# A change to a kernel

A Trainium2 kernel in Tile. Each change is traced through the code before it is run; then its result is given, and at the end why.

## The inputs

From the reference program:

~~~python
D_MODEL = 1024
BATCH = 1
SEQ = 2048
DEPTH = 1
DEC_BATCH = 8
DEC_SEQ = 4
PAST_LEN = 16384
PAGE_SIZE = 128
D_MIX = D_MODEL
W_A = D_MIX // 2
W_B = D_MIX - W_A
H_A = 8
HD_A = W_A // H_A
CONV_W = 4
LRU_C = 8.0
S5_GROUP = 16
G_B = W_B // S5_GROUP
N_S5 = 64
D_FF = 4 * D_MODEL
ALPHA = (2.0 * DEPTH) ** 0.25
BETA = (8.0 * DEPTH) ** -0.25
LN_EPS = 1e-5
kernel_name = "hymba_rglru_s5_deepnorm_adaln_step"
~~~

The reference program's inputs, by name, type and shape:

~~~text
x_prompt: float32 [1, 2048, 1024]
x_sample: float32 [8, 4, 1024]
state_conv: float32 [1, 8, 3, 512]
state_rglru_h: float32 [1, 8, 512]
state_s5_re: float32 [1, 8, 32, 64]
state_s5_im: float32 [1, 8, 32, 64]
c_prompt: float32 [1, 1024]
c_sample: float32 [8, 1024]
ada_w: float32 [1, 1024, 6144]
ada_b: float32 [1, 6144]
in_proj: float32 [1, 1024, 1536]
conv_w: float32 [1, 4, 512]
conv_b: float32 [1, 512]
rg_wr: float32 [1, 8, 64, 64]
rg_br: float32 [1, 8, 64]
rg_wi: float32 [1, 8, 64, 64]
rg_bi: float32 [1, 8, 64]
rg_lam: float32 [1, 512]
s5_a_re: float32 [1, 32, 64]
s5_a_im: float32 [1, 32, 64]
s5_log_dt: float32 [1, 32]
s5_b_re: float32 [1, 32, 64, 16]
s5_b_im: float32 [1, 32, 64, 16]
s5_c_re: float32 [1, 32, 16, 64]
s5_c_im: float32 [1, 32, 16, 64]
s5_d: float32 [1, 32, 16]
glu_w: float32 [1, 512, 512]
glu_b: float32 [1, 512]
out_proj: float32 [1, 1024, 1024]
ln1_g: float32 [1, 1024]
ln1_b: float32 [1, 1024]
mlp_w1: float32 [1, 1024, 4096]
mlp_b1: float32 [1, 4096]
mlp_w2: float32 [1, 4096, 1024]
mlp_b2: float32 [1, 1024]
ln2_g: float32 [1, 1024]
ln2_b: float32 [1, 1024]
~~~

## The kernel

This version passes the check below. Parts that the changes do not touch are left out, as marked.

~~~python
import math
from contextlib import ExitStack
import concourse.bass as bass
import concourse.tile as tile
from concourse import mybir
from concourse.masks import make_identity
from concourse._compat import with_exitstack
F32 = mybir.dt.float32
F32R = mybir.dt.float32r
I32 = mybir.dt.int32
AF = mybir.ActivationFunctionType
ALU = mybir.AluOpType
PSUM = bass.MemoryType.PSUM
DRAM = bass.MemoryType.DRAM
P = 128
D = 1024
KD = D // P
TP = 2048
NS, JS = 8, 4
TS = NS * JS
T = TP + TS
FF = 4096
G, NST, KC = 32, 64, 16
L = 8
NCH = TP // L
NC2 = NCH + 2 * NS
ALPHA = 2.0 ** 0.25
EPS = 1e-5
MAGIC = 12582912.0
@with_exitstack
def trunk(ctx: ExitStack, tc: tile.TileContext, *args):
# ... lines 32 to 35 left out
    V, S, Q, PE, SP = nc.vector, nc.scalar, nc.gpsimd, nc.tensor, nc.sync
    def tt(eng, out, in0, in1, op):
        return eng.tensor_tensor(out=out, in0=in0, in1=in1, op=op)
    def mul(eng, out, x, y):
        return tt(eng, out, x, y, ALU.mult)
    def add(eng, out, x, y):
        return tt(eng, out, x, y, ALU.add)
    def sub(eng, out, x, y):
        return tt(eng, out, x, y, ALU.subtract)
    def ts(eng, out, in0, s1, s2=None, op0=ALU.mult, op1=ALU.add):
        if s2 is None:
            eng.tensor_scalar(out, in0, s1, None, op0)
        else:
            eng.tensor_scalar(out, in0, s1, s2, op0, op1)
    def stt(out, in0, s, in1, op0=ALU.mult, op1=ALU.add):
        return V.scalar_tensor_tensor(out, in0, s, in1, op0, op1)
    def act(out, in_, f, **kw):
        return S.activation(out, in_, f, **kw).ins
    def f32(ap):
        return ap.bitcast(F32)
    def after_all(firsts, thens):
        for x in thens:
            for y in firsts:
                tc.add_manual_dep(x, y.name, mybir.DependencyInfo(mybir.DependencyClass.NoSync,
                                                                  mybir.DependencyReason.DATA), reason="table order")
    def split(hi, lo, src, eng):
        act(hi, src, AF.Copy)
        return sub(eng, lo, src, f32(hi))
    cst = ctx.enter_context(tc.tile_pool(name="cst", bufs=1))
    dr = ctx.enter_context(tc.tile_pool(name="dr", bufs=1, space=DRAM))
    def ctile(shape, nm, dt=F32):
        return cst.tile(shape, dt, tag=nm, name=nm)
    def dtile(shape, nm):
        return dr.tile(shape, F32, tag=nm, name=nm)
    Hd = dtile([KD, P, T], "Hd")
    Ud = dtile([4, L, P, NC2], "Ud")
    Yd = dtile([4, L, P, NC2], "Yd")
    Gd = dtile([4, P, T], "Gd")
    Xd = dtile([4, P, T], "Xd")
    Nd = dtile([KD, P, T], "Nd")
    Od = {g: dtile([4, 4, P, 704], f"Od{g}") for g in (1, 2)}
    Cd = dtile([2, 2, KD, P, 348], "Cd")
    BCd = dtile([4, P, 2, 8, P], "BCd")
    Td = dtile([240, 512], "Td")
    ident = ctile([P, P], "ident")
    make_identity(nc, ident)
    rowsA = [("ada_b", 48)]
    rowsB = [("mlp_b1", 32), ("conv_w", 16), ("conv_b", 4), ("rg_br", 4), ("rg_bi", 4), ("rg_lam", 4), ("glu_b", 4),
             ("mlp_b2", 8), ("ln1_g", 8), ("ln1_b", 8)]
    vec = {}
    mods = ctile([P, 48, 9], "mods")
    sc1p = ctile([P, KD, 9], "sc1p")
    cT = ctile([P, KD, 32], "cT")
    V.memset(cT, 0.0)
    sel = ctile([P, 2, 9], "sel")
    for n in range(2):
        add(V, sel[:, n, :], ident[:, 64 * n:64 * n + 9], ident[:, 64 * n + 32:64 * n + 41])
    ada_w = a["ada_w"][0]
    SH1, SC1, G1, SH2, SC2, G2 = [mods[:, 8 * i:8 * i + 8, :] for i in range(6)]
    xp = a["x_prompt"][0]
    xs = a["x_sample"].rearrange("s j d -> (s j) d")
    inw = a["in_proj"][0]
    xst = {}
    def rpool(name, bufs=1):
        return tc.tile_pool(name=name, bufs=bufs, side="right", reuse_waits="tile")
    def lpool(name, bufs=1):
        return tc.tile_pool(name=name, bufs=bufs, reuse_waits="tile")
    def bank(name, bufs=1):
        return tc.tile_pool(name=name, bufs=bufs, space=PSUM, reuse_waits="tile")
    psum = ctx.enter_context(bank("ps"))
    def ptile(shape, tag, nm):
        return psum.tile(shape, F32, tag=tag, name=nm, bufs=2)
    rp = ctx.enter_context(lpool("rp"))
    def raw_tile(nm):
        return rp.tile([P, D], F32, tag="raw", name=nm, bufs=3)
# ... lines 111 to 115 left out
    def wslot(nm, which, pool, bufs=5):
        return pool.tile([P, D], F32R, tag="w" + which, name=which + nm, bufs=bufs)
    def wpair(nm, src, eng, pool, view=None, scale=None, after_ins=None, hi_on_v=False):
        raw = stage[0]("r" + nm)
        with tc.issue_after(after_ins) if after_ins is not None else ExitStack():
            last_pair[0] = SP.dma_start(raw if view is None else view(raw), src).ins
        wh, wl = wslot(nm, "h", pool), wslot(nm, "l", pool)
        if scale is None:
            if hi_on_v:
                V.tensor_copy(wh, raw)
                sub(eng, wl, raw, f32(wh))
            else:
                split(wh, wl, raw, eng)
        else:
            ts(V, wh, raw, scale)
            stt(wl, raw, scale, f32(wh), ALU.mult, ALU.subtract)
        return wh, wl
    def by_k(t):
        return t.rearrange("p (k c) -> p k c", k=KD)
    def ada_load(sec, k, t):
        last_pair[0] = SP.dma_start(t, ada_w[k * P:(k + 1) * P, sec * D:(sec + 1) * D]).ins
        return t
    def ada_mm(pa, k, ws):
        for e, w in enumerate(ws):
            for n in range(2):
                q = 64 * n + 32 * e
                PE.matmul(pa[q:q + 32, :], cT[:, k + e, :], w[:, n * 512:n * 512 + 512], start=(k == 0),
                          stop=(k == KD - 2), tile_position=(0, q))
    def ada_fin(pa, sec):
        sb = raw_tile(f"adasb{sec}")[:, 0:512]
        V.tensor_copy(sb, pa)
        pm = ptile([P, 4, 2, 9], "C", f"pm{sec}")
        for k in range(4):
            PE.matmul(pm[:, k, :], sb[:, k * P:k * P + P], sel, start=True, stop=True)
        add(V, mods[:, sec * 8:sec * 8 + 8, :].rearrange("p (n k) s -> p k n s", n=2), pm,
            vec["ada_b"][:, sec * 8:sec * 8 + 8].rearrange("p (n k) -> p k n", n=2).unsqueeze(3).to_broadcast([P, 4, 2, 9]))
    def load_w(m, eng, pool, after_ins=None):
        wh, wl = wpair(f"win{m}", inw[:, m * P:m * P + P].rearrange("(k p) c -> p k c", p=P), eng, pool, by_k,
                       after_ins=after_ins)
        return by_k(wh), by_k(wl)
    RAW_GATE = (6, 7)
    GLU_BANKS, OUT_BANKS = "AB", "DB"
    def small(nm, n=4):
        return ctile([P, n], nm)
# ... lines 160 to 166 left out
    def rg_consts():
        z = small("z")
        ez = small("ez")
        s0 = small("s0")
        s1 = small("s1")
        lam = vec["rg_lam"]
        ts(V, z, lam, -1.0, None, ALU.mult)
# ... lines 174 to 177 left out
        mul(V, s0, s0, ez)
        mul(V, s1, s0, s0)
        acc = small("spacc")
        ts(V, acc, s1, 2.0 / 19.0, 2.0 / 17.0)
        for d in (15, 13, 11, 9, 7, 5, 3, 1):
            mul(V, acc, acc, s1)
            ts(V, acc, acc, 2.0 / d, None, ALU.add)
        mul(V, acc, acc, s0)
# ... lines 186 to 189 left out
    def rg_tile(rg, nm, tag, dt=F32, bufs=1, w=288):
        return rg.tile([P, 4, w], dt, tag=tag, name=nm, bufs=bufs)
    def rg_weights(rg):
        wgh = rg.tile([P, 2, 4, P], F32R, tag="wgh", name="wgh")
        wgl = rg.tile([P, 2, 4, P], F32R, tag="wgl", name="wgl")
        wgr = rg.tile([P, 2, 4, P], F32, tag="xc", name="wgr", bufs=2)
        Q.memset(wgr, 0.0)
        for g, key in enumerate(("rg_wr", "rg_wi")):
# ... lines 198 to 201 left out
        sct = rg.tile([24, 512], F32, tag="rr", name="sct")
        SP.dma_start(sct, a["state_conv"][0].rearrange("s w f -> (s w) f"))
        sht = rg.tile([8, 512], F32, tag="gi", name="sht")
# ... lines 205 to 209 left out
        xas = rg.tile([P, 4, NS, 7], F32, tag="xas", name="xas")
        V.tensor_copy(xas[:, :, :, 0:3], pst[:, :, 0:24].rearrange("p f (s w) -> p f s w", w=3))
        h0s = rg.tile([P, 4, NS], F32, tag="h0s", name="h0s")
        V.tensor_copy(h0s, pst[:, :, 24:32])
        rgs.update(wgh=wgh, wgl=wgl, xas=xas, h0s=h0s, h=None)
    def rg_conv(rg, pi):
        last = pi == 7
# ... lines 217 to 243 left out
    def rg_gates(rg, pi):
# ... lines 245 to 259 left out
        if pi:
            after_all(rgs[pi - 1]["root"], sig)
        b.update(rr=rr, gi=gi, th=th, sig=sig)
    def rg_scan(rg, pi):
        b = rgs[pi]
# ... lines 265 to 280 left out
        if last:
            a0 = rr[:, :, npr:n].rearrange("p f (s j) -> p f s j", j=JS)[:, :, :, 0]
            b0 = gi[:, :, npr:n].rearrange("p f (s j) -> p f s j", j=JS)[:, :, :, 0]
            t8 = rg.tile([P, 4, NS], F32, tag="t8", name="t8")
# ... lines 285 to 290 left out
        hp = rg.tile([P, 4], F32, tag="hp", name=f"hp{pi}", bufs=2)
# ... lines 292 to 298 left out
        yh = pool.tile([P, 4, 288], F32R, tag="yah", name=f"yah{pi}")
        yl = pool.tile([P, 4, 288], F32R, tag="yal", name=f"yal{pi}")
        split(yh[:, :, :n], yl[:, :, :n], gt[:, :, :n], Q)
        b["ya"] = (yh, yl)
    with lpool("ab") as ab:
        def halves(nm):
            return [(ab.tile([P, 4, 288], F32R, tag="hh", name=f"{nm}h{q}", bufs=4),
                     ab.tile([P, 4, 288], F32R, tag="hl", name=f"{nm}l{q}", bufs=4)) for q in range(2)]
        def proj(w, hs, nt, nm):
            wh, wl = w
            acc = ptile([P, 288], "A", nm)
            for k in range(KD):
                hh, hl = hs[k // 4]
                kk = k % 4
                PE.matmul(acc[:, :nt], wh[:, k, :], hh[:, kk, :nt], start=(k == 0), stop=False)
                PE.matmul(acc[:, :nt], wh[:, k, :], hl[:, kk, :nt], start=False, stop=False)
                PE.matmul(acc[:, :nt], wl[:, k, :], hh[:, kk, :nt], start=False, stop=(k == KD - 1))
            return acc
        def piece(hb):
            return hb * 256, 256 + (TS if hb == 7 else 0)
        u_out = {}
        WX = V, Q, Q, Q
        XB, WB = 4, 4
        def load_x(hb):
            xst[hb] = []
            for i in range(2):
                x = f32(wslot(f"x{hb}_{i}", "lh"[i], wpb))
                with tc.issue_after(u_out[hb - XB] if hb > 4 else last_pair[0]):
                    last_pair[0] = SP.dma_start(x, xp[hb * 256 + i * P:hb * 256 + i * P + P, :]).ins
                xst[hb].append(x)
        def make_h(hb):
            t0, nt = piece(hb)
            hfs = [ab.tile([P, 4, 288], F32, tag="hf", name=f"hf{hb}_{q}", bufs=2) for q in range(2)]
# ... lines 332 to 375 left out
        BARE = 2
        free = iter(["hh", "hl"] * 4)
        def early_tile(nm):
            return ab.tile([P, 4, 288], F32, tag=next(free), name=nm, bufs=4).rearrange("p f t -> p (f t)")[:, 0:D]
# ... lines 380 to 390 left out
        for nm, rows in (("A", rowsA), ("B", rowsB)):
            n = sum(r for _, r in rows)
            rt = ab.tile([P, 4, 288], F32, tag="hf", name="rt" + nm, bufs=2)[:, 0, 0:P]
# ... lines 394 to 399 left out
        def ada_early(sec, tile_):
            pa = ptile([P, 512], "D", f"pa{sec}")
            for k in range(0, KD, 2):
                ada_mm(pa, k, [ada_load(sec, k + e, tile_(f"ada{sec}_{k + e}")) for e in range(2)])
                for _ in range(2):
                    if vjobs:
                        S.dma_start(*vjobs.pop(0))
            return pa
        def vec_fin(nm):
            rt, rows, n = vec.pop(nm)
            ps = ptile([P, P], "C", "vps" + nm)
            PE.transpose(ps[:, :n], rt[:n, :], ident[:n, :n])
            vt = ctile([P, n], "vec" + nm)
            V.tensor_copy(vt, ps[:, :n])
            o = 0
            for key, r in rows:
                vec[key] = vt[:, o:o + r]
                o += r
# ... lines 418 to 435 left out
        def put_u(hb, m, xb, shift=None):
            ncc = 32 + (16 if hb == 7 else 0)
            if shift is not None:
                ts(V, xb[:, :, 0:32], xb[:, :, 0:32], shift, None, ALU.add)
            u_out[hb] = SP.dma_start(Ud[m, :, :, hb * 32:hb * 32 + ncc].rearrange("j p c -> p j c"), xb[:, :, :ncc]).ins
        for hb in range(8):
# ... lines 442 to 449 left out
            for m in range(4):
# ... lines 451 to 456 left out
                else:
                    xb = ab.tile([P, L, 48], F32, tag="stg", name=f"xb{hb}_{m}", bufs=4)
# ... lines 459 to 463 left out
                if hb >= BARE:
                    put_u(hb, m, xb)
            if not hb:
                ada_fin(pa0, 0)
                rg_consts()
        pair, s5_fin = s5r
        def load_h(hb):
            t0, nt = piece(hb)
            hs = halves(f"b{hb}")
            for q in range(2):
                hh, hl = hs[q]
                hf = ab.tile([P, 4, 288], F32, tag="hf", name=f"hg{hb}_{q}", bufs=2)
# ... lines 476 to 491 left out
        RG_AT = 5
        PAIR_U = [2.0 * i for i in range(16)] + [99]
        for hb in range(8):
# ... lines 495 to 503 left out
                gate_ps[0] = lambda nm: ptile([P, 512], "B", nm)
# ... lines 505 to 511 left out
            for m in range(8):
# ... lines 513 to 517 left out
                st = ab.tile([P, 384], F32, tag="stg", name=f"st{hb}_{m}", bufs=4)
# ... lines 519 to 525 left out
                        pa = ptile([P, 512], "D", f"pa{sec}")
# ... lines 527 to 532 left out
    AG = ctile([P, KD], "AG")
    AB = ctile([P, KD, 9], "AB")
# ... lines 535 to 545 left out
    def rstd_of(pool, mv, nm, np_):
        r = pool.tile([P, 1], F32, tag="rstd", name=nm, bufs=2)[:np_]
        v = pool.tile([P, 1], F32, tag="rvar", name=nm + "v", bufs=2)[:np_]
        t = pool.tile([P, 1], F32, tag="rtmp", name=nm + "t", bufs=2)[:np_]
        ts(V, v, mv[:, 1:2], EPS, None, ALU.add)
        V.tensor_scalar(t.bitcast(I32), v.bitcast(I32), 1, None, ALU.arith_shift_right)
        V.tensor_scalar(r.bitcast(I32), t.bitcast(I32), -1.0, 1597463007.0, ALU.mult, ALU.add)
        ts(V, v, v, -0.5, None, ALU.mult)
        for _ in range(3):
            stt(t, r, v, r, ALU.mult, ALU.mult)
            stt(r, t, 1.5, r, ALU.add, ALU.mult)
        return r
    HW = 348
    p5 = []
    last_w = [None]
    groups = [(0, 696, 348), (696, 692, 346), (1388, 660, 346)]
    NCK = FF // P // 2
    h2 = {}
    def h2_tile(pool, nm, gidx, n):
        h2[nm] = [pool.tile([P, 4, n * HW], F32R, tag=f"h2{nm}{x}", name=f"h2{nm}{x}{gidx}") for x in "hl"]
    def affine(x, ks, gidx, on_v=False):
# ... lines 567 to 578 left out
    def sums(ra, rb, w):
        a1, a2, b1, b2 = ra[..., :w], ra[..., w:], rb[..., :w], rb[..., w:]
        sub(V, a1, a2, a1)
        sub(V, a2, b2, a2)
        sub(V, b2, b2, a1)
        sub(V, b1, b1, b2)
    def h2_put(nm, kk, o, x, eng):
        n = x.shape[-1]
        ks = kk if isinstance(kk, int) else slice(*kk)
        split(h2[nm][0][:, ks, o:o + n], h2[nm][1][:, ks, o:o + n], x, eng)
    def first_rows(kk, hs, tile_):
        g0, npr, w = groups[0]
        rr = []
        for h in hs:
            r = tile_(f"nf{kk}_{h}_{len(hs)}")[:, :2 * w]
            last_w[0] = SP.dma_start(r, Nd[4 * h + kk, :, g0:g0 + 2 * w]).ins
            affine(r.unsqueeze(1), (4 * h + kk,), 0, len(hs) == 1)
            rr.append(r)
        return rr
    def first_h(tile_):
        w = groups[0][2]
        for nm, n in (("b1", 1), ("t13", 2), ("t42", 2)):
            h2_tile(p5r, nm, 0, n)
        for kk in range(4):
            ra, rb = first_rows(kk, (0, 1), tile_)
            h2_put("b1", kk, 0, ra[:, :w], Q)
            sums(ra, rb, w)
            h2_put("t13", kk, 0, ra, Q)
            h2_put("t42", kk, 0, rb, V)
    def first_b2(tile_):
        h2_tile(p5[0], "b2", 0, 2)
        for kk in range(4):
            rb, = first_rows(kk, (1,), tile_)
            h2_put("b2", kk, 0, rb, V if kk % 2 else Q)
# ... lines 613 to 623 left out
        SP.dma_start(Bd[0, kk, :, :w], rr[0][:, :w])
        SP.dma_start(Bd[1, kk, :, :n], rr[1])
        sums(rr[0], rr[1], w)
        SP.dma_start(Bd[2, kk, :, :n], rr[0])
        SP.dma_start(Bd[3, kk, :, :n], rr[1])
    def conv_h(gidx, tile_):
        w = groups[gidx][2]
        for i, nm in enumerate(("b1", "b2", "t13", "t42")):
            h2_tile(p5[0] if nm == "b2" else p5r, nm, gidx, 2 if i else 1)
        e = 0
        for nm, i, o in (("b1", 0, 0), ("b2", 1, 0), ("b2", 1, w), ("t42", 3, 0), ("t13", 2, 0), ("t42", 3, w),
                         ("t13", 2, w)):
            for kk in (0, 2):
                x = tile_(f"h{nm}{gidx}_{o}_{kk}")[:, :2 * w].rearrange("p (k t) -> p k t", k=2)
                with tc.issue_after(last_w[0]):
                    SP.dma_start(x, Od[gidx][i, kk:kk + 2, :, o:o + w].rearrange("k p t -> p k t"))
                h2_put(nm, (kk, kk + 2), o, x, CE[gidx - 1][e])
            e += 1
            yield
    CE = (Q, V, Q, Q, Q, V, V), (Q, V, Q, Q, Q, V, V)
    w1, w2 = a["mlp_w1"][0], a["mlp_w2"][0]
    turn4 = {"s": 0, "r": 0}
    SLOTS, RAWS = ["hhhhhs"], ["ltltltltl"]
    def quad(kind, nm):
        pat = (SLOTS if kind == "s" else RAWS)[0]
        x = pat[turn4[kind] % len(pat)]
        turn4[kind] += 1
        t = p5[0].tile([P, D], F32R, tag="slot" + x, name=nm, bufs=1 if x == "s" else 4) if x in "st" else wslot(nm, x, wpa)
        return t if kind == "s" else f32(t)
    def w_load(t, src):
        with ExitStack() as es:
            if last_w[0] is not None:
                es.enter_context(tc.issue_after(last_w[0]))
            last_w[0] = SP.dma_start(t, src).ins
    def operand(nm, v):
        t = quad("s", nm)
        hi, lo = (t[:, 512 * i:512 * i + 512].rearrange("p (a b) -> p a b", a=v.shape[1]) for i in range(2))
        split(hi, lo, v, Q)
        return hi, lo
    def order_of(gidx, c):
        if c:
            return "a11", "a12", "s2", "s1", "s3", "s4", "a22"
        return ("a11", "a12", "s4", "s2", "s1", "s3", "a22") if gidx else ("a11", "s2", "s1", "s3", "a22", "a12", "s4")
    def weights(gidx, c):
        nm = f"{gidx}_{c}"
        r = []
        for h in range(2):
            t = stage[0](f"rw1{h}_{nm}").rearrange("p (k c) -> p k c", k=4)
            w_load(t, w1[512 * h:512 * h + 512, c * 256:c * 256 + 256].rearrange("(k p) c -> p k c", p=P))
            r.append(t)
        a11, a21 = r[0][:, :, 0:P], r[0][:, :, P:2 * P]
        a12, a22 = r[1][:, :, 0:P], r[1][:, :, P:2 * P]
        at = {"a11": a11, "a12": a12, "a22": a22, "s1": a21, "s2": a11, "s3": a21, "s4": a12}
        ops, led = {}, False
        for key in order_of(gidx, c):
            if key[0] == "s" and not led:
                led = True
                add(V, a21, a21, a22)
                sub(V, a11, a21, a11)
            if key == "s3":
                sub(V, a21, a22, a11)
            elif key == "s4":
                sub(V, a12, a12, a11)
            ops[key] = operand(f"w1{key}_{nm}", at[key])
        return ops
    def weights2(gidx, c):
        r = []
        for f in range(2):
            t = stage[0](f"rw2{f}_{gidx}_{c}")
            w_load(t, w2[(2 * c + f) * P:(2 * c + f) * P + P, :])
            r.append(t)
        return [[operand(f"w2{f}{s_}_{gidx}_{c}", r[f][:, 512 * s_:512 * s_ + 512].unsqueeze(1)) for f in range(2)]
                for s_ in range(2)]
    p4_cm = lpool("p4")
    p4 = p4_cm.__enter__()
    turns = {}
    def rot(tags, nm):
        turns[tags] = turns.get(tags, -1) + 1
        return ptile([P, 512], tags[turns[tags] % len(tags)], nm)
    gate_ps[0] = lambda nm: rot(GLU_BANKS, nm)
    ya_pool[0] = p4
    rg_scan(rg, 1)
    def glu_in(pi):
        last = pi == 7
        npr = 256
        n = npr + (TS if last else 0)
        c0, ncp = pi * 32, 32
        ncc = ncp + (16 if last else 0)
        if pi:
            gy = p4.tile([P, 4, 288], F32, tag="gy", name=f"gy{pi}")
        else:
            gy = raw_tile("gy0").rearrange("p (f t) -> p f t", f=4)
        for f in range(4):
            SP.dma_start(gy[:, f, :npr].rearrange("p (i c) -> p i c", i=L),
                         Yd[f, :, :, c0:c0 + ncp].rearrange("i p c -> p i c"))
        if last:
            Q.tensor_copy(gy[:, :, npr:n], ysm)
        if pi:
            gyh = p4.tile([P, 4, 288], F32R, tag="gyh", name=f"gyh{pi}")
            gyl = p4.tile([P, 4, 288], F32R, tag="gyl", name=f"gyl{pi}")
# ... lines 724 to 729 left out
    for k in range(2):
        wh, wl = wpair(f"glu{k}", a["glu_w"][0][2 * k * P:2 * k * P + 2 * P, :].rearrange("(k p) c -> p k c", p=P), V, wpa,
                       lambda t: t.rearrange("p (k c) -> p k c", k=2))
        gw.append((wh.rearrange("p (k c) -> p k c", k=2), wl.rearrange("p (k c) -> p k c", k=2)))
    hgb = p4.tile([P, 4], F32, tag="hgb", name="hgb")
    ts(V, hgb, vec["glu_b"], 0.5, None, ALU.mult)
# ... lines 736 to 753 left out
    ysm = p4.tile([P, 4, TS], F32, tag="ysm", name="ysm")
# ... lines 755 to 758 left out
    def glu_block(pi):
# ... lines 760 to 763 left out
        yh = p4.tile([P, 4, 288], F32R, tag="ybh", name=f"ybh{pi}", bufs=2)
        yl = p4.tile([P, 4, 288], F32R, tag="ybl", name=f"ybl{pi}", bufs=2)
        glu_t = []
        for m in range(4):
            ms = slice(m * P, m * P + P)
            ac = gate_ps[0](f"glu{pi}_{m}")
            for k in range(4):
                wh, wl = gw[k // 2]
                kk = k % 2
                PE.matmul(ac[:, :n], wh[:, kk, ms], gyh[:, k, :n], start=(k == 0), stop=False)
                PE.matmul(ac[:, :n], wh[:, kk, ms], gyl[:, k, :n], start=False, stop=False)
                PE.matmul(ac[:, :n], wl[:, kk, ms], gyh[:, k, :n], start=False, stop=(k == 3))
            glu_t.append(act(ac[:, :n], ac[:, :n], AF.Tanh, scale=0.5, bias=hgb[:, m:m + 1]))
            stt(gy[:, m, :n], ac[:, :n], 1.0, gy[:, m, :n], ALU.add, ALU.mult)
# ... lines 778 to 791 left out
    def out_block(pi, ya, yb):
        t0 = pi * 256
        tiles = ([(256, TS, True)] if pi == 7 else []) + [(0, P, False), (P, P, False)]
        for ti, (o, w, smp) in enumerate(tiles):
# ... lines 796 to 798 left out
            if smp:
# ... lines 800 to 808 left out
                os_ = p4.tile([P, D], F32, tag="res", name="os")
            for half in range(2):
# ... lines 811 to 818 left out
                for k in range(0 if smp else KD):
                    yh, yl = ya if k < 4 else yb
                    wh, wl = wo[k]
                    kk = k % 4
                    PE.matmul(ac[:w, :], yh[:, kk, o:o + w], wh[:, hs], start=(k == 0), stop=False)
                    PE.matmul(ac[:w, :], yl[:, kk, o:o + w], wh[:, hs], start=False, stop=False)
                    PE.matmul(ac[:w, :], yh[:, kk, o:o + w], wl[:, hs], start=False, stop=(k == KD - 1))
                mul(V, ac[:w, :], ac[:w, :], gr[:w, hs])
                stt(xt[:w, hs], xt[:w, hs], ALPHA, ac[:w, :])
            work = lambda *x, at=(pi, ti, xt, w, smp, t0 + o): norm(*at, *x)
            if pi == 7 and ti in DEFER:
                deferred.append(work)
            else:
                work(p4)
    DEFER = (1, 2)
    deferred = []
    def norm(pi, ti, xt, w, smp, t, pool):
        st = pool.tile([P, 2, 6], F32, tag="st5", name=f"st_{pi}_{ti}", bufs=2)
        mv = pool.tile([P, 2], F32, tag="mv5", name=f"mv_{pi}_{ti}", bufs=2)
# ... lines 838 to 846 left out
        else:
            nT = pool.tile([P, D], F32, tag="res", name=f"nT{pi}_{ti}").rearrange("p (k t) -> p k t", k=KD)
# ... lines 849 to 855 left out
    def state_out():
        for nm, src, n in (("h", hout, 36), ("c", cout, 108)):
            pst = ptile([P, P], "C", "pst" + nm)[:n]
            PE.transpose(pst, src.rearrange("p f i -> p (f i)"), ident)
            ho = p4.tile([P, P], F32, tag="o" + nm, name="o" + nm)[:n]
# ... lines 861 to 871 left out
    g1r = p4.tile([P, D], F32, tag="g1r", name="g1r")
    g1_rows(g1r, 0, P)
    rg_conv(rg, 2)
    for pi in range(8):
# ... lines 876 to 879 left out
        if pi == 7:
# ... lines 881 to 883 left out
            def spare(tags, bufs, n):
                it = iter(tags * 3)
                return lambda nm: p4.tile([P, n], F32, tag=next(it), name=nm, bufs=bufs)
            stage[0] = spare(("ybh", "ybl"), 2, D)
            SLOTS[0] = "hl"
            wts = weights(0, 0)
            turn4["s"] = 4
            SLOTS[0] = "hhhhhs"
            stage[0] = spare(("gy", "gyh", "gyl"), 1, 2 * HW)
            first_h(stage[0])
# ... lines 894 to 904 left out
    with lpool("p5") as p5_:
        p5.append(p5_)
        acc = p5_.tile([P, 4, 4, HW], F32, tag="acc", name="acc")
        PRODUCTS = (("a11", "b11", True, (0,)), ("s1", "t1", False, (2, 3)), ("a12", "b21", False, (0,)),
                    ("s2", "t2", True, (2,)), ("s4", "b22", False, (2,)), ("s3", "t3", True, (3,)),
                    ("a22", "t4", True, (1,)))
        def block(q):
            return acc[:, 2 * q:2 * q + 2].rearrange("p a j t -> p (a j) t")
        def mlp1(gidx, c, wts=None):
            g0, npr, w = groups[gidx]
            ops = wts or weights(gidx, c)
            nm = f"{gidx}_{c}"
            hid = [p5_.tile([P, 2, HW], F32, tag="hid", name=f"hid{q}_{nm}", bufs=8) for q in range(2)]
            hid = [t[:, :, :w] for t in hid]
            def prod(key, rt, o, on=None):
                ps = rot(M1_BANKS, f"m1{key}_{nm}")[:, :w] if on is None else on
                wh, wl = ops[key]
                hh, hl = h2[rt]
                for k in range(4):
                    for i, (x, h) in enumerate(((wh, hh), (wh, hl), (wl, hh))):
                        PE.matmul(ps, x[:, k, :], h[:, k, o:o + w], start=(on is None and k + i == 0),
                                  stop=(k == 3 and i == 2), skip_group_check=on is not None)
                return ps
            def vt(v):
                return p5r.tile([P, HW], F32, tag="v", name=f"{v}_{nm}", bufs=3)[:, :w]
            def bias(f):
                return vec["mlp_b1"][:, 2 * c + f:2 * c + f + 1]
            def square(v, on_act=False):
                if on_act:
                    act(v, v, AF.Relu)
                    act(v, v, AF.Square)
                else:
                    stt(v, v, 0.0, v, ALU.max, ALU.mult)
            def put(f, q, ps, s):
                v = hid[q][:, f, :]
                stt(v, ps, bias(f), s, ALU.add, ALU.add)
                square(v, SQA[2 * f + q])
            s1, u2, u4 = vt("s1"), vt("u2"), vt("u4")
            v01, v10 = hid[1][:, 0, :], hid[0][:, 1, :]
            x = p5_s = None
            for key in order_of(gidx, c):
                if key == "a11":
                    x = prod(key, "b1", 0)
                    act(s1, x, AF.Copy)
                elif key == "a12":
                    put(0, 0, prod(key, "b2", 0), s1)
                elif key == "s2":
                    prod(key, "t42", w, x)
                    act(u2, x, AF.Copy)
                elif key == "s1":
                    p5_s = prod(key, "t13", 0)
                    add(V, u4, p5_s, u2)
                    if gidx and not c:
                        add(V, v01, v01, u4)
                        square(v01, SQA[1])
                elif key == "s3":
                    prod(key, "t13", w, x)
                    act(u2, x, AF.Copy)
                    put(1, 1, p5_s, u2)
                elif key == "s4":
                    ps = prod(key, "b2", w)
                    if gidx and not c:
                        act(v01, ps, AF.Identity, bias=bias(0))
                    else:
                        put(0, 1, ps, u4)
                else:
                    prod(key, "t42", 0, x)
                    act(v10, x, AF.Relu, bias=bias(1))
                    act(v10, v10, AF.Square)
            return hid
        lows = {}
        def behind(key, nm):
            return tc.issue_after(lows[nm]) if key in BEH else ExitStack()
        def part(nm, v):
            hh = p5_.tile([P, 2, HW], F32R, tag="hidh", name="h" + nm, bufs=PB)[:, :, :v.shape[2]]
            hl = p5_.tile([P, 2, HW], F32R, tag="hidl", name="l" + nm, bufs=PB)[:, :, :v.shape[2]]
            lows[nm.split('_', 1)[1]] = split(hh, hl, v, V).ins
            return hh, hl
        def mlp2_seven(gidx, c0, hids, steps=None):
            g0, npr, w = groups[gidx]
            pairs = []
            for i in range(0, len(hids), 2):
                av = {}
                for key, c, h in (("a11", 0, 0), ("a21", 0, 1), ("a22", 1, 1), ("a12", 1, 0)):
                    t = stage[0](f"q{key}_{gidx}_{c0 + i}").rearrange("p (f d) -> p f d", f=2)
                    r0 = 2 * (c0 + i + c) * P
                    w_load(t, w2[r0:r0 + 2 * P, 512 * h:512 * h + 512].rearrange("(f p) d -> p f d", p=P))
                    av[key] = t
                pairs.append((f"{gidx}_{c0 + i}", av, {"b11": hids[i][0], "b12": hids[i][1], "b21": hids[i + 1][0],
                                                       "b22": hids[i + 1][1]}))
            def lead(av, key, dst, x, y, op=sub):
                op(V, av[dst], av[x], av[y])
                av[key] = av[dst]
            def tail(bv, key, dst, x, y):
                sub(V, bv[dst], bv[x], bv[y])
                bv[key] = bv[dst]
            def prepare(l, nm, av, bv):
                if l == "s1":
                    with behind("s1", nm):
                        lead(av, "s1", "a21", "a21", "a22", add)
                    with behind("t1", nm):
                        tail(bv, "t1", "b12", "b12", "b11")
                elif l == "s2":
                    with behind("s2", nm):
                        lead(av, "s2", "a11", "s1", "a11")
                    with behind("t2", nm):
                        tail(bv, "t2", "t1", "b22", "t1")
                elif l == "s4":
                    with behind("s4", nm):
                        lead(av, "s4", "a12", "a12", "s2")
                elif l == "s3":
                    with behind("s3", nm):
                        lead(av, "s3", "s1", "a22", "s2")
                    with behind("t3", nm):
                        tail(bv, "t3", "b11", "t2", "b11")
                elif l == "a22":
                    with behind("t4", nm):
                        tail(bv, "t4", "b21", "b21", "t2")
            taken = [c0 > 0] * 4
            banks = None
            for l, r, grows, to in PRODUCTS:
                rs = []
                for nm, av, bv in pairs:
                    prepare(l, nm, av, bv)
                    rs.append(part(f"{r}_{nm}", bv[r]))
                fresh = not (grows and banks)
                if not grows:
                    ps = [rot(M2_BANKS, f"m2{l}_{gidx}_{c0}_{b}")[:, :w] for b in range(4)]
                else:
                    if fresh:
                        banks = [ptile([P, 512], X_BANKS[b], f"m2x_{gidx}_{c0}_{b}")[:, :w] for b in range(4)]
                    ps = banks
                for s_ in range(2):
                    for n, ((nm, av, bv), (hh, hl)) in enumerate(zip(pairs, rs)):
                        wh, wl = operand(f"w2{l}{s_}_{nm}", av[l][:, :, 256 * s_:256 * s_ + 256])
                        for jj in range(2):
                            js = slice(jj * P, jj * P + P)
                            for f in range(2):
                                for e, (x, h) in enumerate(((wh, hh), (wh, hl), (wl, hh))):
                                    PE.matmul(ps[2 * s_ + jj], x[:, f, js], h[:, f, :], start=(fresh and n + f + e == 0),
                                              stop=(n == len(pairs) - 1 and f + e == 3), skip_group_check=not fresh)
                    for b in (2 * s_, 2 * s_ + 1):
                        for q in to:
                            dst = acc[:, q, b, :w]
                            if taken[q]:
                                add(V, dst, ps[b], dst)
                            else:
                                act(dst, ps[b], AF.Copy)
                for q in to:
                    taken[q] = True
                if steps:
                    next(steps, None)
        def finish(gidx, av, r, k, t, n):
            np_ = max(0, min(n, groups[gidx][1] - t))
            if np_:
                act(av[:, :np_], av[:, :np_], AF.Identity, scale=G2[:, k, 0:1], bias=AB[:, k, 0:1])
            if np_ < n:
                sv = av[:, np_:n].rearrange("p (s j) -> p s j", j=JS)
                mul(V, sv, sv, G2[:, k, 1:9].unsqueeze(2).to_broadcast([P, NS, JS]))
                add(V, sv, sv, AB[:, k, 1:9].unsqueeze(2).to_broadcast([P, NS, JS]))
            stt(av, r, AG[:, k:k + 1], av)
        def mlp2_plain(gidx, sts, t0, n, ahead=None):
            g0, npr, w = groups[gidx]
            ops = [(wh, hh[:, f, t0:t0 + n], hl[:, f, t0:t0 + n]) for wh, (hh, hl) in sts for f in range(2)]
            for dt_ in (0, 4, 1, 5, 2, 6, 3, 7):
                ds_ = slice(dt_ % 4 * P, dt_ % 4 * P + P)
                if ahead:
                    ahead.pop(0)()
                ps = rot("AB" if t0 else "ABCD", f"m2_{gidx}_{t0}_{dt_}")
                for i, (wh, hh, hl) in enumerate(ops):
                    xh, xl = wh[dt_ // 4][i % 2]
                    PE.matmul(ps[:, :n], xh[:, 0, ds_], hh, start=(i == 0), stop=False)
                    PE.matmul(ps[:, :n], xh[:, 0, ds_], hl, start=False, stop=False)
                    PE.matmul(ps[:, :n], xl[:, 0, ds_], hh, start=False, stop=(i == len(ops) - 1))
                for q in range(2):
                    lo, hi = max(t0, q * w), min(t0 + n, q * w + w)
                    mid = min(hi, npr)
                    if lo < hi:
                        av = block(q)[:, dt_, lo - q * w:mid - q * w]
                        if dt_ in ON_ACT[t0 > 0] and mid - lo > P:
                            ft = p5r.tile([P, HW], F32, tag="v", name=f"ft_{t0}_{dt_}", bufs=3)[:, :mid - lo]
                            act(ft, ps[:, lo - t0:mid - t0], AF.Copy, scale=G2[:, dt_, 0:1])
                            add(Q, av, av, ft)
                        else:
                            stt(av, ps[:, lo - t0:mid - t0], G2[:, dt_, 0:1], av)
                    if mid < hi:
                        t32 = p5_.tile([P, NS, JS], F32, tag="t32", name=f"t32_{dt_}", bufs=2)
                        mul(V, t32, ps[:, mid - t0:hi - t0].rearrange("p (s j) -> p s j", j=JS),
                            G2[:, dt_, 1:9].unsqueeze(2).to_broadcast([P, NS, JS]))
                        av = block(q)[:, dt_, mid - q * w:hi - q * w].rearrange("p (s j) -> p s j", j=JS)
                        add(V, av, av, t32)
        def spill(gidx):
            w = groups[gidx][2]
            for i in (0, 2, 3, 1):
                k = 4 * (i % 2)
                SP.dma_start(Cd[gidx, i // 2, k:k + 4, :, :w].rearrange("k p t -> p k t"), acc[:, i, :, :w])
        def ln2(gidx, q, o, w, gb, last=False, ends=((0, 0), (0, 0)), banks="CC"):
            g0, npr, hw = groups[gidx]
            t = q * hw + o
            if gidx == 2:
                y = quad("r", f"y5_{gidx}{q}_{o}")
                src = block(q)[:, :, o:o + w]
            else:
                y = raw_tile(f"y5_{gidx}{q}_{o}")
                src = y.rearrange("p (k t) -> p k t", k=KD)[:, :, :w]
                res = p5_.tile([P, D], F32, tag="res", name=f"n5_{gidx}{q}_{o}").rearrange("p (k t) -> p k t", k=KD)[:, :, :w]
# ... lines 1111 to 1115 left out
            with tc.high_priority():
                st = p5_.tile([P, 2, 6], F32, tag="st5", name=f"st5_{gidx}{q}_{o}", bufs=2)
# ... lines 1118 to 1125 left out
                mv = p5_.tile([P, 2], F32, tag="mv5", name=f"mv5_{gidx}{q}_{o}", bufs=2)
                V.bn_aggr(mv[:w], st[:w])
                rs = p5_.tile([P, 1], F32, tag="rs5", name=f"rs5_{gidx}{q}_{o}", bufs=2)[:w]
# ... lines 1129 to 1134 left out
                hv = p5_.tile([P, 2], F32, tag="hv5", name=f"hv5_{gidx}{q}_{o}", bufs=2)[:w]
# ... lines 1136 to 1138 left out
                if not last:
                    nm = p5_.tile([P, 1], F32, tag="nm5", name=f"nm5_{gidx}{q}_{o}", bufs=2)[:w]
# ... lines 1141 to 1157 left out
        def ln2_rows(gidx):
            gb = []
            for key in ("ln2_g", "ln2_b"):
                t = raw_tile(f"{key}{gidx}")
                src = a[key]
                SP.dma_start(t, bass.AP(tensor=src.tensor, offset=src.offset, ap=[[0, P], [1, D]]))
                gb.append(t)
            return gb
        BEH = ("s4", "t3", "t4")
        SQA = (0, 1, 1, 1)
        PB = 3
        M1_BANKS, M2_BANKS, X_BANKS = "ADB", "CD", "ABAB"
        LATE = range(2, 14, 2)
        STAGE = range(4, 12)
        epst = sel[:, 0, 0:1]
        V.memset(epst, EPS)
        stage[0] = lambda nm: quad("r", nm)
        nxt = weights(0, 1)
        parts_ = iter("hlhl")
        first_b2(lambda nm: f32(p5_.tile([P, 2, HW], F32R, tag="hid" + next(parts_), name=nm, bufs=PB)).rearrange("p f t -> p (f t)"))
        late = []
        DEFC = 0
        for gidx in range(3):
            c0 = 0
            while c0 < NCK - 2 * (gidx == 2):
                hids = []
                for c in range(c0, min(c0 + 4, NCK - 2 * (gidx == 2))):
                    hids.append(mlp1(gidx, c, wts))
                    wts, nxt = nxt, None
# ... lines 1187 to 1189 left out
                    if late and c in LATE:
                        q, o = late.pop(0)
                        if gb is None:
                            gb = ln2_rows(gidx - 1)
                        ln2(gidx - 1, q, o, min(P, groups[gidx - 1][2] - o), gb)
                    if not gidx and c in STAGE:
                        i = STAGE.index(c)
                        stage_h(1 + i // 4, i % 4, raw_tile)
                steps = None
                if gidx < 2 and c == NCK - 1:
                    steps = conv_h(gidx + 1, raw_tile)
                mlp2_seven(gidx, c0, hids, steps)
                if steps:
                    wts = weights(gidx + 1, 0)
                    for _ in steps:
                        pass
                    spill(gidx)
                c0 += len(hids)
            late = [(q, o) for q in range(2) for o in range(0, groups[gidx][2], P)]
            gb = None
        hids = [mlp1(2, c) for c in (NCK - 2, NCK - 1)]
        g0, npr, w = groups[2]
        sts = []
        for i, tag in enumerate(("b1", "t42")):
            h2_tile(p5r, tag, 3, 1 if i == 0 else 2)
            hh, hl = (t.rearrange("p k t -> p (k t)")[:, :4 * w].rearrange("p (f t) -> p f t", f=2) for t in h2[tag])
            for q in range(2):
                split(hh[:, :, q * w:q * w + w], hl[:, :, q * w:q * w + w], hids[i][q], V)
            sts.append((weights2(2, NCK - 2 + i), (hh, hl)))
            SLOTS[0] = "slll"
            turn4["s"] = 0
        def fin_row(k):
            r = raw_tile(f"na{k}")[:, :2 * w]
            SP.dma_start(r, Nd[k, :, g0:g0 + 2 * w])
            for q in range(2):
                finish(2, block(q)[:, k, :w], r[:, q * w:q * w + w], k, q * w, w)
        rows = [lambda k=k: fin_row(k) for k in (0, 4, 1, 5, 2, 6, 3, 7)]
        PARTS = ((0, 436, ((0, 116), (116, 115), (231, 115), (346, 90))), (436, 256, ((564, 128), (436, 128))))
        ON_ACT = (), (0, 4)
        VV, VQ, QQ = (1, 1), (1, 0), (0, 0)
        ENDS = (VQ, VQ), (QQ, QQ), (VQ, VQ), (QQ, QQ), (VQ, VV), None
        LT_BANKS = "CC", "DD", "CC", "DD", "AB", "CC"
        for e, (t0, n, tiles) in enumerate(PARTS):
            mlp2_plain(2, sts, t0, n, rows if e == 0 else None)
            if e == 0:
                gb = ln2_rows(2)
            for i, (o, m) in enumerate(tiles):
                q = o // w
                ln2(2, q, o - q * w, m, gb, e == len(PARTS) - 1 and i == len(tiles) - 1, ENDS[4 * e + i],
                    LT_BANKS[4 * e + i])
def expf(V, ts, stt, tt, small, out, x, n):
    kf = small("ex_k", n)
    r = small("ex_r", n)
    p = small("ex_p", n)
# ... lines 1244 to 1257 left out
def s5(ctx, nc, tc, a, outs, rpool, ps, ident, scratch, o):
    V, S, Q, PE, SP = nc.vector, nc.scalar, nc.gpsimd, nc.tensor, nc.sync
# ... lines 1260 to 1263 left out
    W = 48
    last = o["last"]
    def load(out, in_):
        with tc.issue_after(last[0]):
            SP.dma_start(out, in_)
    PB = slice(32, 48)
    GB = slice(0, 32)
    top, bot = slice(0, 64), slice(64, 128)
    def tp(shape, nm):
        return ps(shape, "C", nm)
    def yp(shape, nm):
        return ps(shape, "B", nm)
    sc = ctx.enter_context(rpool("s5c"))
    def keep(shape, nm):
        return sc.tile(shape, F32, tag=nm, name=nm)
    rho = keep([P, 16], "rho")
    A4r = keep([P, 32], "A4r")
    A4i = keep([P, 32], "A4i")
    H0 = keep([P, 8, 32], "H0")
    H0w = keep([P, 8, 32], "H0w")
    VS = keep([P, 8, 32], "VS")
    FIN = keep([P, 2, 16], "FIN")
    Es = keep([P, 16, 2, 16], "Es")
    def turn(eng, E, f0, f1, w):
        src = E[:, :, :, 0:w]
        sh = list(src.shape)
        mul(eng, f0, src, E[:, :, 0:1, w - 1:w].to_broadcast(sh))
        mul(eng, f1, src, E[:, :, 1:2, w - 1:w].to_broadcast(sh))
        sub(eng, E[:, :, 0, w:2 * w], f0[:, :, 0], f1[:, :, 1])
        add(eng, E[:, :, 1, w:2 * w], f0[:, :, 1], f1[:, :, 0])
    with rpool("s5b") as pool:
        def one(shape, nm, dt=F32):
            return pool.tile(shape, dt, tag=nm, name=nm)
        def slot(shape, nm, i):
            return pool.tile(shape, F32, tag=f"slot{i}", name=nm)
        def small(nm, n=W):
            return one([P, n], "s5" + nm)
        rw = slot([W, 3, P], "rw", 0)
        for i, key in enumerate(("s5_a_re", "s5_a_im")):
# ... lines 1303 to 1341 left out
        PR = one([P, 9, W], "PR")
        PI = one([P, 9, W], "PI")
# ... lines 1344 to 1349 left out
        for w in (1, 2, 4):
            br = PR[:, w:w + 1, :].to_broadcast([P, w, W])
            bi = PI[:, w:w + 1, :].to_broadcast([P, w, W])
            lo, hi = slice(1, 1 + w), slice(1 + w, 1 + 2 * w)
            mul(V, t0[:, :w], PR[:, lo], br)
            mul(V, t1[:, :w], PI[:, lo], bi)
            sub(V, PR[:, hi], t0[:, :w], t1[:, :w])
            mul(V, t0[:, :w], PR[:, lo], bi)
            mul(V, t1[:, :w], PI[:, lo], br)
            add(V, PI[:, hi], t0[:, :w], t1[:, :w])
        mul(V, rho, mag[:, PB], mag[:, PB])
        mul(V, rho, rho, rho)
# ... lines 1362 to 1385 left out
        for dst, key in ((Br, "s5_b_re"), (Bi, "s5_b_im")):
# ... lines 1387 to 1404 left out
        for dst, s0, half, sg, src in ((Q1, 7, top, 1, PR), (Q1, 7, bot, 1, PI), (Q2, 7, top, -1, PI),
                                       (Q2, 7, bot, 1, PR), (R1, 1, top, 1, PR), (R1, 1, bot, -1, PI),
                                       (R2, 1, top, -1, PI), (R2, 1, bot, -1, PR)):
# ... lines 1408 to 1410 left out
        CT = []
        for i, key in enumerate(("s5_c_re", "s5_c_im")):
# ... lines 1413 to 1435 left out
        for i, key in enumerate(("state_s5_re", "state_s5_im")):
# ... lines 1437 to 1440 left out
        for src, dst in ((sr, H0), (sw, H0w)):
# ... lines 1442 to 1448 left out
        for b in range(4):
            gs = slice(8 * b, 8 * b + 8)
            Bx = slot(shp, f"Bx{b}", 0)
            CA = slot(shp, f"CA{b}", 1)
            tm = slot(shp, f"tm{b}", 2)
            def pb(q):
                return q[:, gs, :].unsqueeze(3).to_broadcast(shp)
            def kb(q):
                return q.unsqueeze(2).to_broadcast(shp)
# ... lines 1458 to 1497 left out
    def pt_(shape, nm, tag, dt=F32, bufs=1):
        return pool.tile(shape, dt, tag=tag, name=nm, bufs=bufs)
    def pair(p, spare):
        b, q = divmod(p, 4)
        g0 = 2 * q
        U = pt_([P, 2, NC2], f"U{p}", "U", bufs=2)
# ... lines 1504 to 1506 left out
        M = pt_([P, 2, 2, P], f"M{p}", "M", bufs=2)
# ... lines 1508 to 1510 left out
        SP.dma_start(Tf, bass.AP(tensor=td.tensor, offset=td.offset, ap=[[512, P], [16 * 512, 8], [1, 32]]))
        E = pt_([P, 2, NCH], f"E{p}", "E", bufs=2)
# ... lines 1513 to 1594 left out
        for i, dst in enumerate((o_srs, o_sis)):
            SP.dma_start(dst[0].rearrange("(h s) g n -> (s g) h n", h=2), so[:, :, i, :])
    yield pair, fin
_INS = ["x_prompt", "x_sample", "state_conv", "state_rglru_h", "state_s5_re", "state_s5_im", "c_prompt", "c_sample",
# ... lines 1599 to 1601 left out
_OUTS = [((1, 2048, 1024), "float32"), ((8, 4, 1024), "float32"), ((1, 1, 3, 512), "float32"),
# ... lines 1603 to 1605 left out
def kernel(**inputs):
# ... lines 1607 to 1613 left out
    for name in _INS:
        v = _np.ascontiguousarray(inputs[name])
        arrays[f"in_{name}_dram"] = v
        args.append(nc.dram_tensor(f"in_{name}_dram", v.shape, _mybir.dt.from_np(v.dtype), kind="ExternalInput").ap())
    for i, (shape, dtype) in enumerate(_OUTS):
        dt = _mybir.dt.from_np(_np.dtype(dtype))
        args.append(nc.dram_tensor(f"out_{i}_dram", shape, dt, kind="ExternalOutput").ap())
# ... lines 1621 to 1625 left out
~~~

## The check

Each version is built for the chip and then run in the instruction-level simulator with its race detector on. The run must end, and the outputs must be finite and agree with the reference within bounds. A version can fail by a data race, a semaphore race, a deadlock, NaN or inf, wrong values, a read of memory that it has not written, or a refusal by the build. The simulator fills memory that was never written with NaN and refuses most reads of bytes that still belong to an earlier tile. Tile gives a tile its slot at its first write; tiles of one tag take their slots in the order in which the code first writes them, while other ready work may be reordered; a deadlock over slots is found when the kernel is built. The race detector takes semaphore waits and drains, with what follows from them, as order. Queue order serves between TensorE's matmuls and transposes, except in the row-tile case below; on another engine it does not order a compute instruction's write after an earlier compute instruction's read, whatever the distance. It also counts as data races, when nothing orders them, two engines on one PSUM bank and 32-partition quadrant, reads included; two matmuls from different row tiles of one tiling mode into one bank and quadrant; and two Pool instructions in which different Q7 cores both read or both write the same 16 partitions, the cores being counted from each operand's start partition. A wait on an engine's compute instruction covers its earlier compute instructions. Most reads of SBUF or PSUM bytes last written under another tensor's name are refused, padding included.

## Change 1, to the kernel above

~~~diff
--- before.py
+++ after.py
@@ -77,6 +77,8 @@
     Cd = dtile([2, 2, KD, P, 348], "Cd")
     BCd = dtile([4, P, 2, 8, P], "BCd")
     Td = dtile([240, 512], "Td")
+    W1d = dr.tile([16, 7, P, D], F32, tag="W1d", name="W1d")
+    W2d = dr.tile([8, 7, 2, P, D], F32, tag="W2d", name="W2d")
     ident = ctile([P, P], "ident")
     make_identity(nc, ident)
     rowsA = [("ada_b", 48)]
@@ -643,29 +645,41 @@
     CE = (Q, V, Q, Q, Q, V, V), (Q, V, Q, Q, Q, V, V)
     w1, w2 = a["mlp_w1"][0], a["mlp_w2"][0]
     turn4 = {"s": 0, "r": 0}
-    SLOTS, RAWS = ["hhhhhs"], ["ltltltltl"]
+    SLOTS, RAWS, READY = ["hhhhhs"], ["ltltltltl"], "hlthlthlthlthls"
+    turn4["c"] = 0
+    KEYS = ("a11", "a12", "a22", "s1", "s2", "s3", "s4")
     def quad(kind, nm):
-        pat = (SLOTS if kind == "s" else RAWS)[0]
+        pat = READY if kind == "c" else (SLOTS if kind == "s" else RAWS)[0]
         x = pat[turn4[kind] % len(pat)]
         turn4[kind] += 1
         t = p5[0].tile([P, D], F32R, tag="slot" + x, name=nm, bufs=1 if x == "s" else 4) if x in "st" else wslot(nm, x, wpa)
-        return t if kind == "s" else f32(t)
+        return f32(t) if kind == "r" else t
     def w_load(t, src):
         with ExitStack() as es:
             if last_w[0] is not None:
                 es.enter_context(tc.issue_after(last_w[0]))
             last_w[0] = SP.dma_start(t, src).ins
-    def operand(nm, v):
+    def both(t, n):
+        return [t[:, 512 * i:512 * i + 512].rearrange("p (a b) -> p a b", a=n) for i in range(2)]
+    def operand(nm, v, keep=None):
         t = quad("s", nm)
-        hi, lo = (t[:, 512 * i:512 * i + 512].rearrange("p (a b) -> p a b", a=v.shape[1]) for i in range(2))
+        hi, lo = both(t, v.shape[1])
         split(hi, lo, v, Q)
+        if keep is not None:
+            SP.dma_start(keep, f32(t))
         return hi, lo
+    def kept(nm, src, n):
+        t = quad("c", nm)
+        w_load(f32(t), src)
+        return both(t, n)
     def order_of(gidx, c):
         if c:
             return "a11", "a12", "s2", "s1", "s3", "s4", "a22"
         return ("a11", "a12", "s4", "s2", "s1", "s3", "a22") if gidx else ("a11", "s2", "s1", "s3", "a22", "a12", "s4")
     def weights(gidx, c):
         nm = f"{gidx}_{c}"
+        if gidx:
+            return {key: kept(f"w1{key}_{nm}", W1d[c, KEYS.index(key)], 4) for key in order_of(gidx, c)}
         r = []
         for h in range(2):
             t = stage[0](f"rw1{h}_{nm}").rearrange("p (k c) -> p k c", k=4)
@@ -684,7 +698,7 @@
                 sub(V, a21, a22, a11)
             elif key == "s4":
                 sub(V, a12, a12, a11)
-            ops[key] = operand(f"w1{key}_{nm}", at[key])
+            ops[key] = operand(f"w1{key}_{nm}", at[key], W1d[c, KEYS.index(key)])
         return ops
     def weights2(gidx, c):
         r = []
@@ -985,7 +999,7 @@
             pairs = []
             for i in range(0, len(hids), 2):
                 av = {}
-                for key, c, h in (("a11", 0, 0), ("a21", 0, 1), ("a22", 1, 1), ("a12", 1, 0)):
+                for key, c, h in () if gidx else (("a11", 0, 0), ("a21", 0, 1), ("a22", 1, 1), ("a12", 1, 0)):
                     t = stage[0](f"q{key}_{gidx}_{c0 + i}").rearrange("p (f d) -> p f d", f=2)
                     r0 = 2 * (c0 + i + c) * P
                     w_load(t, w2[r0:r0 + 2 * P, 512 * h:512 * h + 512].rearrange("(f p) d -> p f d", p=P))
@@ -993,8 +1007,9 @@
                 pairs.append((f"{gidx}_{c0 + i}", av, {"b11": hids[i][0], "b12": hids[i][1], "b21": hids[i + 1][0],
                                                        "b22": hids[i + 1][1]}))
             def lead(av, key, dst, x, y, op=sub):
-                op(V, av[dst], av[x], av[y])
-                av[key] = av[dst]
+                if not gidx:
+                    op(V, av[dst], av[x], av[y])
+                    av[key] = av[dst]
             def tail(bv, key, dst, x, y):
                 sub(V, bv[dst], bv[x], bv[y])
                 bv[key] = bv[dst]
@@ -1036,7 +1051,11 @@
                     ps = banks
                 for s_ in range(2):
                     for n, ((nm, av, bv), (hh, hl)) in enumerate(zip(pairs, rs)):
-                        wh, wl = operand(f"w2{l}{s_}_{nm}", av[l][:, :, 256 * s_:256 * s_ + 256])
+                        at = W2d[c0 // 2 + n, KEYS.index(l), s_]
+                        if gidx:
+                            wh, wl = kept(f"w2{l}{s_}_{nm}", at, 2)
+                        else:
+                            wh, wl = operand(f"w2{l}{s_}_{nm}", av[l][:, :, 256 * s_:256 * s_ + 256], at)
                         for jj in range(2):
                             js = slice(jj * P, jj * P + P)
                             for f in range(2):
~~~

### Trace

1. The diff, hunk by hunk.
 - Two DRAM tiles: W1d [16,7,P,D] and W2d [8,7,2,P,D], F32.
 - `quad` gains kind "c" over READY with its own counter `turn4["c"]`; "r" still returns an f32 view, "s" and "c" return F32R.
 - `operand` gains `keep`, an SP store of the whole slot. `kept` loads a slot back. `both` makes the two halves.
 - `weights` returns loaded operands when `gidx` is nonzero, otherwise it stores each operand to W1d.
 - `mlp2_seven` skips the w2 loads and `lead` when `gidx` is nonzero, and uses W2d.
 - Tags touched: wh (5 slots), wl (5), slott (4), slots (1). No PSUM tag or shape changes.

2. Who writes W1d before its first read? `weights(0, 0)` runs in the pi == 7 block, `weights(0, 1)` at `nxt`, and c = 2..15 through `ops = wts or weights(gidx, c)` or an earlier call in the group loop. That covers rows 0..15. `order_of` holds all seven keys in each ordering. The first read is `weights(1, 0)`, traced after the c = 15 chunk. Both sides name one tile, so the RAW dependency is tracked. Closed by `W1d[c, KEYS.index(key)]` on both sides.

3. Do the stored values depend on the order? In both orders s2 = a21 + a22 - a11, s1 = a21 + a22, s3 = a22 - s2 and s4 = a12 - s2. The key a12 precedes s4, and s1 precedes s3. Each operand is split at its own point, so the stored numbers suit groups 1 and 2 as well.

4. W2d index: `c0 // 2 + n`. Trips c0 = 0, 4, 8, 12 with n = 0, 1 give 0..7. In group 2 the last trip has c0 = 12 with hids 12 and 13, one pair, index 6. All were written in group 0, with both s_. The slot is [P, 1024] for 2 x 512 columns; `both(t, 2)` gives [P, 2, 256] halves, the same as `v.shape[1]` = 2 when writing. In bounds.

5. With `av` empty, does anything index it? `lead` tests `not gidx` before touching it, and `av[l]` is evaluated only in the else branch. `tail` uses `bv` only. No KeyError.

6. Is the DMA legal? `SP.dma_start(keep, f32(t))` is F32 to F32, and `w_load(f32(t), src)` is F32 to F32. The Trainium skill's DMA page ties casts to the GpSimd path; no cast arises here. The loaded bits were already written as F32R by `split`. Whether a builder insists that an F32R matmul operand be written by a rounding instruction, the Trainium skill does not say; this stays a small open risk.

7. READY is "hlt" four times plus "hls": h 5, l 5, t 4, s 1, which matches the buffer counts exactly. One chunk takes seven tiles and its readers follow in code order. Each product in `mlp2_seven` reads its tiles immediately after they are loaded. No wait cycle appears there.

8. The counters are the next place. Kinds "s" and "r" are no longer advanced in groups 1 and 2, yet `weights2` at the end still takes its slots with `quad("s", ...)`. Which slots does it now get, given that the pattern "hhhhhs" holds an s with `bufs=1`?

9. Count of `turn4["s"]` in group 0. After `weights(0, 0)` it is set by `turn4["s"] = 4`. Chunks 1..15 take 15 x 7 = 105. `mlp2_seven` runs four times, each with 7 products x 2 s_ x 2 pairs = 28, so 112. Total: 4 + 105 + 112 = 221.

10. Before the change, group 1 added 16 x 7 + 112 = 224. Group 2 added 14 x 7 for c = 0..13, 2 x 7 for chunks 14 and 15, and `mlp2_seven` 28 x 3 + 14 = 98, which is 210. Total: 221 + 224 + 210 = 655. 655 mod 6 = 1, so the four operands of `weights2(2, 14)` took positions 1, 2, 3, 4: h, h, h, h. The s slot stayed free for what follows.

11. After the change, groups 1 and 2 use only `turn4["c"]`, so the count on arrival is 221. 221 mod 6 = 5. The four operands of `weights2(2, 14)` take positions 5, 0, 1, 2: s, h, h, h. The first, w2 f = 0, s_ = 0, occupies the only "slots" buffer.

12. Then `SLOTS[0] = "slll"` and `turn4["s"] = 0` run at the end of iteration i = 0. The second `weights2(2, 15)` takes s, l, l, l. Its first operand is again on tag "slots", `bufs=1 if x == "s"`, and its first write is the `split` in `operand`.

13. Can the first holder be released before that write? Its readers are the matmuls in `mlp2_plain`: `ops` is built from `for wh, (hh, hl) in sts for f in range(2)`, and `xh, xl = wh[dt_ // 4][i % 2]` reads tile [0][0] for dt_ = 0..3. Those reads occur in both PARTS, at t0 = 0 and t0 = 436. The last is traced long after `weights2(2, 15)`.

14. Could those reads run first anyway? For dt_ = 0 the accumulation goes i = 0, 1 from chunk 14, then i = 2, 3 from chunk 15. Operand i = 2 is `wh[0][0]` of chunk 15, precisely the tile that waits for the s slot. The second part's reads of the first s tile follow the first part on TensorE and need the same chunk-15 operand themselves. So chunk 15's s tile waits for the release of chunk 14's s tile, and that release waits for matmuls needing chunk 15's s tile. The cycle is closed by program structure; no reordering of ready work breaks it.

15. Could unprinted lines shift the count? The three lines left out in the group loop sit beside the chunk handling. Each group-0 chunk's operands are needed once, and the old total of 655 lands exactly on four h slots with s reserved for "slll", which supports the count. A start at any of 2..5 would also hit s.

16. The "r" counter also shifts. Its tiles are staging or LN rows on l and t. The three l tiles of the last operands leave two l slots, and t has four. No second cycle is needed for the finding.

17. Weighing: DRAM coverage, order and values hold; F32R loading is an unsettled builder question. The shifted rotation puts two long-lived operands on a single-buffer tag, on every schedule. The forecast is a slot deadlock found when the kernel is built.

Verdict before the run: it deadlocks (chance of passing: 4 in 100).

### Result

The version deadlocked.

~~~text
DeadlockException: Deadlock detected!
Tile w200_2_15_22099 (needed by I-22100, InstActivation from kernel.py::53) is waiting for a slot of tag 'slots' of pool 'p5' (bufs=1); all of that tag's slots are held by w200_2_14_22077.
Tile m2_2_436_0_22427 (needed by I-22428, InstMatmult from kernel.py::1095) is waiting for a slot of tag 'A' of pool 'ps' (bufs=2); all of that tag's slots are held by m2_2_0_0_22119, m2_2_0_2_22211.
Tile m2_2_436_6_22516 (needed by I-22517, InstMatmult from kernel.py::1095) is waiting for a slot of tag 'B' of pool 'ps' (bufs=2); all of that tag's slots are held by m2_2_436_4_22446, m2_2_436_5_22482.
If the tiles on a line above must be live at the same time, raise bufs= for their tag or give some of them another tag.
  line 1640, in kernel: with _tile.TileContext(nc, schedule_with_timeline_sim=True) as tc:
~~~

## Trying a fix

Steps 8 to 14 found it: `w200_2_15_22099` is chunk 15's first operand, and `w200_2_14_22077` the chunk-14 holder of tag 'slots' (bufs=1). The 'A' and 'B' lines follow from that wait. Repair: restart the "s" count before `weights2`.

~~~diff
--- before.py
+++ after.py
@@ -1230,4 +1230,5 @@
         g0, npr, w = groups[2]
         sts = []
+        turn4["s"] = 0
         for i, tag in enumerate(("b1", "t42")):
             h2_tile(p5r, tag, 3, 1 if i == 0 else 2)
~~~

With the count at 0 the chunk-14 operands take h, h, h, h out of five, and "slll" finds the s slot held only by a finished chunk's load. The shifted "r" rows have two l and four t slots beside the three long-lived l operands, which suffices. No space is added. The remaining risk is hidden behind the deadlock: F32R matmuls reading slots filled by a plain F32 DMA may be refused later in the build. Chance of passing: 77 in 100.

The patched version passed the check.

The pass confirms that restarting the count cures the fault; the F32R loads raised no refusal, and the patched version was not run on a chip. Nothing of the change is given up, and no order is added. "Steps 8 to 14 found it" takes in too much: step 14's closing link is false. Another place is `SLOTS[0] = "slll"`: with "hlll" there instead of the restart, chunk 14 would keep the s slot and chunk 15 would take a fourth of the five h slots. That was not run.

## Why change 1 failed

The deciding rule, from the message and the check's terms, is that a slot is freed only after its tile's last reader. Before the change the remainder 1 protected these lines: chunk 14's four operands fell on h, and "slll" found s free.

The link that closes the cycle is a PSUM slot, not the order of the second part's operands. The first part's dt_ 0 and 2 hold both slots of A and wait at i = 2 for chunk 15's first operand. The second part reads chunk 14's first operand already at i = 0, but `rot("AB" ...)` sends its dt_ 0 to 3 to A as well, where no slot comes free.

On a chip. The build stops while the instructions are being ordered, so no program exists and nothing reaches a chip.

The trace in hindsight. The forecast before the run was right. Steps 9 to 12 decided it; their counts 221 and 655 and remainders 5 and 1 recount correctly. Step 14 is false at "need the same chunk-15 operand themselves": the second part's reads of chunk 14's s tile are i = 0, ahead of the chunk-15 operand at i = 2. Its "follow the first part on TensorE" is also false as an order: m2_2_436_4 and m2_2_436_5 held B slots while the first part's dt_ 0 was stuck. Step 15 guessed at left-out lines; the message naming the chunk-14 tile as holder settles that doubt. The patched version keeps the F32R loads and passed, which settles step 6's doubt for this check.

To carry over. When a change adds or removes calls that advance a shared rotation counter, recount its value at each later user, above all where a long-lived tile may land on a single-buffer tag. Then trace which other slots, PSUM slots included, the last readers of that tile need.
